# A change to a kernel

A Trainium2 kernel in raw Bass. Each change is traced through the code before it is run; then its result is given, and at the end why.

## The inputs

From the reference program:

~~~python
D_MODEL = 1024
BATCH = 1
SEQ = 512
DEPTH = 2
N_MIXERS = 2
HEAD_DIM = 64
V_DIM = 2 * HEAD_DIM
N_HEADS = D_MODEL // V_DIM
QK_WIDTH = N_HEADS * 2 * HEAD_DIM
V_WIDTH = N_HEADS * V_DIM
ROT_DIM = HEAD_DIM // 4
ROPE_THETA = 500000.0
Q_BLOCK = 128
CONV_WIDTH = 3
CONV_DIM = D_MODEL
D_FF = 4 * D_MODEL
EPS = 1e-6
N_ATTN = (DEPTH + 1) // 2
N_CONV = DEPTH // 2
N_A_LAYERS = DEPTH // 2
N_B_LAYERS = DEPTH - N_A_LAYERS
DN_ALPHA = (2 * DEPTH) ** 0.25
DN_BETA = (8 * DEPTH) ** -0.25
SSD_EXPAND = 2
SSD_D_INNER = SSD_EXPAND * D_MODEL
SSD_HEAD_DIM = 64
SSD_N_HEADS = SSD_D_INNER // SSD_HEAD_DIM
SSD_N_GROUPS = 8
SSD_HEADS_PER_GROUP = SSD_N_HEADS // SSD_N_GROUPS
SSD_D_STATE = 128
SSD_CONV = 4
SSD_CHUNK = 128
SSD_GN = SSD_N_GROUPS * SSD_D_STATE
SSD_CONV_DIM = SSD_D_INNER + 2 * SSD_GN
SSD_IN_DIM = 2 * SSD_D_INNER + 2 * SSD_GN + SSD_N_HEADS
SSD_DT_MIN = 0.001
SSD_DT_MAX = 0.1
MLA_N_HEADS = D_MODEL // 128
MLA_Q_RANK = 384
MLA_KV_RANK = 256
MLA_NOPE = 128
def setup_inputs(seed=0):
    out = dict(first_inputs(seed))
    for name, value in second_inputs(seed + 1).items():
        if name != "x":
            out[name + "_2"] = value
    return out
def setup_inputs(seed=0):
    import zlib
    import numpy as np
    out = dict(_drawn_inputs(seed))
    spreads = {}
    factors = {'attn_lambda_q2': 8.0,
     'norm_mlp_post': 3.092,
     'ssd_conv_b_2': 8.0,
     'ssd_D_2': 8.0,
     'ssd_norm_g_2': 8.0,
     'kv_norm_g_2': 8.0,
     'kv_up_k_2': 3.083,
     'q_down_proj_2': 2.676,
     'q_norm_g_2': 8.0,
     'q_up_proj_2': 2.731,
     'ffn_conv_b_2': 6.678}
    for name, (base, spread) in spreads.items():
        noise = np.random.default_rng([zlib.crc32(name.encode()), seed]).standard_normal(out[name].shape)
        drawn = base * np.exp(spread * noise) if base else spread * noise
        out[name] = __import__('jax').numpy.asarray(drawn.astype(out[name].dtype))
    for name, factor in factors.items():
        out[name] = (out[name] * factor).astype(out[name].dtype)
    return out
~~~

## The kernel

This version passes the check below. Parts that the changes do not touch are left out, as marked.

~~~python
import math
from contextlib import ExitStack, contextmanager
import numpy as np
import concourse.bass as bass
from concourse import mybir
F32 = mybir.dt.float32
F32R = mybir.dt.float32r
I32 = mybir.dt.int32
ACT = mybir.ActivationFunctionType
ALU = mybir.AluOpType
AX_X = mybir.AxisListType.X
P = 128
T = 512
TB = T // P
D = 1024
DT_ = D // P
HEADS = 8
NEG = -float(2 ** 100)
SEED = 8
# ... lines 20 to 23 left out
HALF_ROT = 8
# ... lines 25 to 30 left out
GROUPS = 8
# ... lines 32 to 36 left out
FFN_T = FFN // P
FFN_HALVES = (10, 12)
MLA_NOPE, MLA_ROPE = 128, 64
# ... lines 40 to 47 left out
    at, n = {}, 0
# ... lines 49 to 52 left out
        at[name] = n
# ... lines 54 to 56 left out
    at, n = {}, 0
    for name, k in (("ident", P), ("ones", P), ("rot2", P), ("causal", P), ("mask", P),
                    ("cos", T), ("sin", T)):
        at[name] = n
# ... lines 61 to 65 left out
        self.first = None
# ... lines 67 to 73 left out
        self.slot, self.k, self.width, self.source, self.use, self.freed = slot, k, width, source, use, freed
# ... lines 75 to 77 left out
def program(nc, a, out, sections=SECTIONS):
    ctx = ExitStack()
    V, NV = vector_columns()
    C, NC = constant_columns()
    def sb(name, shape, dt=F32):
        return ctx.enter_context(nc.sbuf_tensor(name, shape, dt))
    xT = sb("xT", [P, DT_, T])
    acc = sb("acc", [P, DT_, T])
# ... lines 86 to 89 left out
    hh = sb("hh", [P, DT_, T], F32R)
    hl = sb("hl", [P, DT_, T], F32R)
# ... lines 92 to 105 left out
    ln = sb("ln", [P, 16])
    ps = ctx.enter_context(nc.psum_tensor("ps", [P, 8, T], F32))
    ident, ones = con[:, C["ident"]:C["ident"] + P], con[:, C["ones"]:C["ones"] + P]
    rot2 = con[:, C["rot2"]:C["rot2"] + P]
    ident_r, mask_r = cr[:, 0:P], cr[:, P:2 * P]
    causal = con[:, C["causal"]:C["causal"] + P].rearrange("p (a t) -> p a t", a=1).to_broadcast([P, 2, P])
    running = nc.dram_tensor("running", (SSD_H, RUN_W), F32, kind="Internal").ap()
    stat4, rstd4, half4 = sm[:, 0:4], sm[:, 4:8], sm[:, 8:12]
    lam = sm[:, 12:13]
    mx, nm, den, inv = sm[:, 16:24], sm[:, 24:32], sm[:, 32:40], sm[:, 40:48]
    oss, ovar, orstd = sm[:, 48:52], sm[:, 52:56], sm[:, 56:60]
    subg = sm[:, 60:61]
# ... lines 118 to 124 stand in the diff
        landed = [new(f"landed{k}") for k in range(RING)]
        hi_done = new("hi_done")
        lo_done = new("lo_done")
        multiplied = new("multiplied")
        gathered = new("gathered")
        sq_sum = new("sq_sum")
        shifted = new("shifted")
        ln_small = new("ln_small")
# ... lines 133 to 137 left out
        cross_stat = new("cross_stat")
        cross_var = new("cross_var")
        cross_rstd = new("cross_rstd")
        cross_bc = new("cross_bc")
# ... lines 142 to 154 left out
        normed = new("normed")
        x_new = new("x_new")
        h_hi = new("h_hi")
        h_lo = new("h_lo")
# ... lines 159 to 239 left out
        z_silu = new("z_silu")
# ... lines 241 to 270 left out
    def v(name, j=0):
        if isinstance(j, int):
            return vec[:, V[name] + j:V[name] + j + 1]
        return vec[:, bass.ds(j + V[name], 1)]
# ... lines 275 to 296 left out
    for section in sections:
# ... lines 298 to 307 left out
        elif section.startswith("mlp"):
            layer = int(section[-1])
# ... lines 310 to 313 left out
        elif section.startswith("ffn"):
            layer = int(section[-1])
# ... lines 316 to 367 left out
        st.first = len(slabs)
# ... lines 369 to 379 left out
    def load_slabs(sp, first, end, behind=None):
        for n, slab in enumerate(slabs[first:end], first):
# ... lines 382 to 385 left out
            to = stg[:, slab.slot, 0:slab.k * slab.width].rearrange("p (k c) -> p k c", k=slab.k)
            width = slab.width // len(slab.source)
            for m, source in enumerate(slab.source):
                sp.dma_start(to[:, :, m * width:(m + 1) * width], source).then_inc(s.landed[slab.slot], 16)
            if behind:
                behind(sp, n)
    class Split:
        def __init__(self):
            self.hi_next = self.lo_next = 0
        def hi(self, act, end):
            while self.hi_next < min(end, len(slabs)):
# ... lines 397 to 399 left out
                act.activation(wh[:, slab.slot, w], stg[:, slab.slot, w], ACT.Copy).then_inc(s.hi_done, 1)
                self.hi_next += 1
        def lo(self, pool, end):
            while self.lo_next < min(end, len(slabs)):
                slab = slabs[self.lo_next]
                pool.wait_ge(s.hi_done, self.lo_next + 1)
                w = slice(0, slab.k * slab.width)
                pool.tensor_tensor(wl[:, slab.slot, w], stg[:, slab.slot, w], wh[:, slab.slot, w].bitcast(F32),
                                   ALU.subtract).then_inc(s.lo_done, 1)
                self.lo_next += 1
    split = Split()
# ... lines 411 to 437 left out
    def multiply_together(pe, st, parts, i, h):
        for pos, _ in parts:
            pe.wait_ge(s.lo_done, st.at(pos, i) + 1)
        for j in range(DT_):
            h.ready(pe, j)
            for pos, po in parts:
                slot, width = slabs[st.at(pos, i)].slot, slabs[st.at(pos, i)].width
                w = slice(j * width, j * width + po.shape[0])
                end = product(pe, po, wh[:, slot, w], wl[:, slot, w], hh[:, j, :], hl[:, j, :], j == 0, j == DT_ - 1)
# ... lines 447 to 452 left out
    def tally(name, n):
        tallies[name] = tallies.get(name, 0) + n
        return tallies[name] - n
    class Dense:
        def __init__(self, st, xh, xl, parts, ready, kind, gather=None, from_parts=False, tail=0):
            self.gather, self.from_parts, self.tail = gather, from_parts, tail
            self.shift = gather == "sums"
            self.st, self.xh, self.xl, self.parts, self.ready, self.kind = st, xh, xl, parts, ready, kind
            self.tiles = len(st.slabs) // parts
            self.ring = 4 if tail else min(self.tiles, 4)
            self.bank = 4 if parts > 1 or (self.tiles > 4 and not tail) else 0
            self.full = DT_ - tail
            self.before = acc_before[0]
# ... lines 466 to 472 stand in the diff
        def order(self):
            return [(n, n // self.tiles, n % self.tiles) for n in range(self.full)]
        early, rows, ahead = 0, {}, False
        def part(self, pe, n, end):
            self.rows = dict(self.rows)
            j0 = self.rows.get(n, 0)
            if j0 == 0:
                pe.wait_ge(s.lo_done, self.st.at(n, 0) + 1)
            slab = slabs[self.st.at(n, 0)]
            for j in range(j0, end):
                w = slice(j * P, (j + 1) * P)
# ... lines 484 to 486 left out
        def begin(self, count, banks, ahead=False):
# ... lines 488 to 509 left out
        def tensor(self, pe):
            st = self.st
            for n, i, t in self.order()[self.early:]:
                if n not in self.rows:
                    pe.wait_ge(s.acc_done, SEED + self.before + self.bank_user(n))
# ... lines 515 to 532 left out
        def scalar(self, act):
# ... lines 534 to 536 left out
            for n, i, t in self.order():
                hi_after(act, st, (t + 1) * self.parts - 1, i)
                if self.gather == "squares":
                    act.wait_ge(s.acc_done, n + (SEED + self.before + 1))
                    act.wait_ge(s.sq_sum, n + (SEED + self.g0))
                    act.activation(tmp[:, 4 + n % 2, :], tile(acc, n), ACT.Square).then_inc(s.acc_sq, 1)
        def shift_sum(self, pe):
# ... lines 544 to 547 left out
            end.then_inc(s.cross_stat, 1)
        def shift_spread(self, pe):
            pe.wait_ge(s.cross_var, self.v0["cross_var"] + 1)
# ... lines 551 to 553 left out
            end.then_inc(s.cross_bc, 1)
        def shift_mean(self, dve):
            dve.wait_ge(s.cross_stat, self.v0["cross_stat"] + 1)
            dve.tensor_scalar(half_mean, ps[:, self.sum_bank, 0:4], 1.0 / (2 * P), None, ALU.mult)\
                .then_inc(s.cross_var, 1)
            dve.wait_ge(s.cross_bc, self.v0["cross_bc"] + 1)
        def shifts(self):
            return (2, 3, 4, 5, 0, 1, 6, 7) if self.ahead else (2, 0, 1, 3, 4, 5, 6, 7)
        def shift_tile(self, dve, n):
# ... lines 563 to 567 left out
            end.then_inc(s.shifted, 1)
        def wait_shift(self, eng, n):
            eng.wait_ge(s.shifted, self.sh0 + self.shifts().index(n) + 1)
# ... lines 571 to 574 left out
        def shifted_square(self, act, n):
            k = self.square_order().index(n)
            if n > 1:
                act.wait_ge(s.acc_done, SEED + self.before + n + 1)
            else:
                self.wait_shift(act, n)
            if self.ahead and k == 0:
                act.wait_ge(s.acc_done, SEED + self.before + TB)
            act.wait_ge(s.sq_sum, SEED + self.g0 + k)
# ... lines 584 to 635 left out
        def shifted_gpsimd(self, pool):
            def low(n):
                lo_after(pool, self.st, (n % self.tiles + 1) * self.parts - 1, n // self.tiles)
# ... lines 639 to 657 left out
        def evict(self, dve, n, po, cols=slice(0, T)):
# ... lines 659 to 666 left out
        def vector(self, dve):
# ... lines 668 to 672 left out
            for j, i, t in self.order():
# ... lines 674 to 683 left out
                if self.gather:
                    dve.wait_ge(s.acc_sq, j + (self.sq0 + 1))
                    src = tmp[:, 4 + j % 2, :]
# ... lines 687 to 692 left out
        def done(self, eng, j):
            eng.wait_ge(s.acc_done, SEED + self.before + j + 1)
    tiles_before = [0]
    hidden_before = [0]
    class Up:
# ... lines 698 to 713 left out
        ahead, more = 4, 2
        first = 4
# ... lines 716 to 749 left out
    def half_columns(half):
        return slice(half * T // 2, (half + 1) * T // 2)
    class Reduction:
# ... lines 753 to 755 left out
        def __init__(self, n, width, eps, bank, bank_in=7, squares=None):
# ... lines 757 to 768 left out
        def stat(self, pe, j):
            pe.wait_ge(s.stat_in, self.q0 + j + 1)
            src = tmp[:, 4 + j % 2, :]
# ... lines 772 to 824 left out
    class Plain:
        gain = None
# ... lines 827 to 830 left out
    class PreNorm:
# ... lines 832 to 854 left out
        def vector(self, dve):
# ... lines 856 to 858 left out
            for j in range(DT_):
                dve.wait_ge(s.h_hi, self.h + j + 1)
                dve.scalar_tensor_tensor(hl[:, j, :], xT[:, j, :], self.g(j), hh[:, j, :].bitcast(F32), ALU.mult,
                                         ALU.subtract).then_inc(s.h_lo, 1)
            for j in range(DT_):
                dve.wait_ge(s.acc_sq, self.sq0 + j + 1)
                dve.wait_ge(s.sq_sum, SEED + self.g0 + j + 1)
                dve.tensor_tensor(gather, gather, ps[:, j % 2, :], ALU.add).then_inc(s.sq_sum, 1)
        def stat(self, pe):
            pe.wait_ge(s.const_in, 8 * 16)
            pe.wait_ge(s.sq_sum, SEED + self.g0 + DT_ + 1)
# ... lines 870 to 872 left out
            end.then_inc(s.cross_stat, 1)
        def variance(self, dve):
            dve.wait_ge(s.cross_stat, self.v0["cross_stat"] + 1)
            dve.tensor_scalar(stat4, ps[:, self.BANK, 0:4], 1.0 / D, None, ALU.mult).then_inc(s.cross_var, 1)
        def spread(self, pe):
            pe.wait_ge(s.cross_rstd, self.v0["cross_rstd"] + 1)
            for b in range(TB):
                end = pe.transpose(ps[:, self.BANK, b * P:(b + 1) * P], rstd4[:, b:b + 1].to_broadcast([P, P]), ident)
            end.then_inc(s.cross_bc, 1)
        def tables(self, dve):
            dve.wait_ge(s.cross_bc, self.v0["cross_bc"] + 1)
# ... lines 884 to 888 left out
        def gpsimd(self, pool):
            split.lo(pool, 3)
            pool.wait_ge(s.cross_var, self.v0["cross_var"] + 1)
            pool.tensor_tensor(rstd4, stat4, half4, ALU.pow).then_inc(s.cross_rstd, 1)
        def ready(self, pe, k):
            pe.wait_ge(s.h_lo, self.h + k + 1)
    class Crossing:
        STAT, SPREAD = (5, 9)
# ... lines 897 to 913 left out
        def number(self, half, n):
            return half * len(self.tail) + n - self.tail[0]
        def tail_products(self, pe, half):
            d = self.dense
            st, cols = d.st, half_columns(half)
# ... lines 919 to 938 left out
        def bank_free(self, pe, half, n):
            d = self.dense
            users = [m + 1 for m in range(d.full) if d.bank_of(m) == self.bank[half, n]]
            pe.wait_ge(s.acc_done, SEED + d.before + max(users, default=1))
            if d.shift and d.parts == 1 and not d.ahead:
                for k in range(d.full - 2, d.full):
                    if self.bank[half, n] == 5 + k % 2:
                        pe.wait_ge(s.sq_sum, SEED + d.g0 + k + 2)
        def head_products(self, pe, half):
            parts = self.next.head(pe)
            cols = half_columns(half)
            if half == 0:
                for k, _ in parts:
                    pe.wait_ge(s.lo_done, k + 1)
            first = self.next.first if half == 1 else len(parts)
            for some in (parts[:first], parts[first:]):
                for j in range(DT_ if some else 0):
                    pe.wait_ge(s.h_lo, self.then.h + half * DT_ + j + 1)
                    for k, po in some:
                        slab = slabs[k]
                        w = slice(j * slab.width, j * slab.width + po.shape[0])
                        end = product(pe, po[:, cols], wh[:, slab.slot, w], wl[:, slab.slot, w], hh[:, j, cols],
                                      hl[:, j, cols], j == 0, j == DT_ - 1)
                        if half == 1 and j == DT_ - 1:
                            end.then_inc(s.multiplied, 1)
                    if some[0] is parts[0]:
                        yield j
                    elif j == 2:
                        self.next.turn_in(pe)
        def tensor(self, pe):
            for _ in self.tail_products(pe, 0):
                pass
# ... lines 971 to 987 stand in the diff
            bank, cols, k = self.bank[half, n], half_columns(half), self.number(half, n)
            act.wait_ge(s.tail_acc, self.e0 + k + 1)
            act.activation(ps[:, bank, cols], acc[:, n, cols], ACT.Square).then_inc(s.acc_sq, 1)
        def scalar(self, act):
            split.hi(act, self.split_at + self.ahead())
            for n in self.tail:
                self.tail_square(act, 0, n)
            for n in self.tail[:-1]:
                self.tail_square(act, 1, n)
            for j in range(DT_):
                self.high(act, 0, j)
                if j == (1 if self.next else 0):
                    self.tail_square(act, 1, DT_ - 1)
            if self.next:
                split.hi(act, self.split_at + self.ahead() + 1)
            for j in range(DT_):
                self.high(act, 1, j)
            if self.next:
                split.hi(act, self.split_at + self.ahead() + self.next.more)
        def ahead(self):
            return self.next.ahead if self.next else 0
        def tail_out(self, dve, half, n):
            d, k = self.dense, self.number(half, n)
            if half == 0:
                dve.wait_ge(s.tail_mm, self.m0 + k + 1)
            else:
                wait_product(dve, d.st, (n % d.tiles + 1) * d.parts - 1, n // d.tiles)
            cols = half_columns(half)
            d.evict(dve, n, ps[:, self.bank[half, n], cols], cols).then_inc(s.tail_acc, 1)
        def tail_sum(self, dve, half, n):
            k, cols = self.number(half, n), half_columns(half)
            dve.wait_ge(s.acc_sq, self.q0 + k + 1)
            dve.wait_ge(s.sq_sum, self.a0 + k)
            room = self.squares[:, cols]
            dve.tensor_tensor(room, room, ps[:, self.bank[half, n], cols], ALU.add).then_inc(s.sq_sum, 1)
        def vector(self, dve):
            for n in self.tail:
# ... lines 1025 to 1039 stand in the diff
                            self.tail_sum(dve, 1, n)
                        self.tail_out(dve, 1, DT_ - 1)
                    if half == 0 and j == total:
# ... lines 1043 to 1051 stand in the diff
            pool.wait_ge(s.cross_var, self.v1 + half + 1)
            pool.tensor_tensor(rstd4[:, b], stat4[:, b], half4[:, b], ALU.pow).then_inc(s.cross_rstd, 1)
        def low(self, eng, half, j):
            cols = half_columns(half)
            eng.wait_ge(s.h_hi, self.then.h + half * DT_ + j + 1)
# ... lines 1057 to 1064 stand in the diff
            pool.wait_ge(s.h_lo, self.then.h + 1)
            for j in range(1, DT_):
                self.low(pool, 0, j)
                if j == 3:
                    self.power(pool, 1)
            split.lo(pool, self.split_at + self.ahead() + 1)
            for j in range(DT_):
                self.low(pool, 1, j)
            split.lo(pool, self.split_at + self.ahead() + self.next.more)
        def done(self, eng, j, half=1):
            eng.wait_ge(s.x_new, self.x + half * DT_ + j + 1)
    class SquareCrossing(Crossing):
        squares = gather
        def __init__(self, gain, layer, dense, then, factor=None):
            super().__init__(gain, layer, dense, then())
            self.factor = factor
            self.s1, self.v1, self.b1 = tally("cross_stat", 2), tally("cross_var", 2), tally("cross_bc", 2)
            self.n = tally("norm", 2 * DT_)
        def stat(self, pe, half):
            bank = self.bank[half, DT_ - 1]
            pe.wait_ge(s.sq_sum, self.a0 + self.number(half, DT_ - 1) + 1)
# ... lines 1086 to 1088 left out
            end.then_inc(s.cross_stat, 1)
        def spread(self, pe, half):
            bank = self.bank[half, DT_ - 1]
            pe.wait_ge(s.cross_rstd, self.r0 + half + 1)
            for b in (2 * half, 2 * half + 1):
                end = pe.transpose(ps[:, bank, b * P:(b + 1) * P], rstd4[:, b:b + 1].to_broadcast([P, P]), ident)
            end.then_inc(s.cross_bc, 1)
        def source(self, j):
            return acc[:, j, :] if self.then.gain else xT[:, j, :]
        def high(self, act, half, j):
            cols = half_columns(half)
# ... lines 1100 to 1109 stand in the diff
            sums = ps[:, self.bank[half, DT_ - 1], half * T // 2 + 2 * half:half * T // 2 + 2 * half + 2]
            if self.factor:
                self.factor.wait_factor(dve)
                dve.scalar_tensor_tensor(stat4[:, b], sums, 1.0 / D, r_four[:, b], ALU.mult,
                                         ALU.add).then_inc(s.cross_var, 1)
            else:
                dve.tensor_scalar(stat4[:, b], sums, 1.0 / D, EPS, ALU.mult, ALU.add).then_inc(s.cross_var, 1)
        def first(self, dve, half, j):
            cols = half_columns(half)
            if j == 0:
                dve.wait_ge(s.cross_bc, self.b1 + half + 1)
            room = ps[:, self.scratch, 256 * (j % 2):256 * (j % 2) + 256]
            dve.scalar_tensor_tensor(room, acc[:, j, cols], v(self.gain, self.layer * DT_ + j),
                                     ps[:, self.bank[half, DT_ - 1], cols], ALU.mult, ALU.mult).then_inc(s.normed, 1)
        def second(self, dve, half, j):
            cols, k = half_columns(half), half * DT_ + j
            room = ps[:, self.scratch, 256 * (j % 2):256 * (j % 2) + 256]
            dve.wait_ge(s.normed, self.n + k + 1)
            dve.tensor_tensor(xT[:, j, cols], xT[:, j, cols], room, ALU.add).then_inc(s.x_new, 1)
    class LayerCrossing(Crossing):
        squares = gather2
        def __init__(self, gain, bias, layer, dense, last=False):
# ... lines 1132 to 1138 stand in the diff
            tally("gathered", dense.summed())
            self.h = 0 if last else self.then.h
        def bank_free(self, pe, half, n):
            super().bank_free(pe, half, n)
            if self.dense.parts == 1 and (half, n) == (1, DT_ - 1):
                pe.wait_ge(s.shifted, self.dense.sh0 + DT_)
        def stat(self, pe, half):
# ... lines 1146 to 1151 stand in the diff
                if src is gather2:
                    pe.wait_ge(s.sq_sum, self.a0 + self.number(half, DT_ - 1) + 1)
                for b in range(2):
                    c = n0 + b * P
# ... lines 1156 to 1182 stand in the diff
        def variance(self, dve, half):
            dve.wait_ge(s.cross_stat, self.s1 + half + 1)
# ... lines 1185 to 1211 stand in the diff
    SCORE = {(c, 3): (c, 0) for c in range(2)} | {(c, 2): (2 + c, 0) for c in range(2)}
    SCORE |= {(c, 0): (2 + c, 384) for c in range(2)} | {(c, 1): (4, 256 * c) for c in range(2)}
    def score_place(h, c, b):
        return (6, 0) if (c, b) == (1, 1) and 0 < h < HEADS - 1 else SCORE[c, b]
    POFF = {0: 0, 1: 128, 2: 384, 3: 768}
    def attended(eng_transpose, src, done):
        for kt in (0, 1, 3, 2):
            bank, off = TRI[kt]
            for b in range(kt, TB):
                end = eng_transpose(ps[:, bank, off + (b - kt) * P:off + (b - kt + 1) * P],
                                    src[:, POFF[b] + kt * P:POFF[b] + (kt + 1) * P], ident)
            if kt != 1:
                end.then_inc(done, 1)
    class DiffAttention:
        V_, Q_, K_, A_ = 8, 9, 10, 11
# ... lines 1227 to 1231 left out
        def project(self, pe, h, c, j0=0):
            multiply(pe, self.st, c, h, ps[:, 5 + c, :], hh, hl, 0, j0=j0)
        def rows(self, pe, h, c, j0, j1):
            number = self.st.at(c, h)
            slot = slabs[number].slot
            pe.wait_ge(s.lo_done, number + 1)
            for j in range(j0, j1):
                w = slice(j * P, (j + 1) * P)
                product(pe, ps[:, 5 + c, :], wh[:, slot, w], wl[:, slot, w], hh[:, j, :], hl[:, j, :], j == 0, False)
# ... lines 1241 to 1285 left out
        def rotate(self, sp, h, c):
# ... lines 1287 to 1289 left out
            else:
                sp.wait_ge(s.sq_sum, SEED + self.h.g0 + 1)
            for base in (0, 64):
                for half in range(2):
                    to, src = (slice(base + x * HALF_ROT, base + (x + 1) * HALF_ROT) for x in (half, 1 - half))
                    sp.dma_start(tmp[to, 3 + c, :], tmp[src, c, :]).then_inc(s.rotated[c], 16)
# ... lines 1296 to 1306 left out
        def tensor(self, pe):
            def norm(j):
# ... lines 1309 to 1355 left out
        def exps(self, act, h):
            for n, b in enumerate(ORDER):
                act.wait_ge(s.negmax, 4 * h + MAXED[b])
                for c in range(2):
                    bank, off = score_place(h, c, b)
                    w = (b + 1) * P
                    act.activation(self.prob[c][:, POFF[b]:POFF[b] + w], ps[:, bank, off:off + w], ACT.Exp,
                                   bias=nm[:, 2 * n + c:2 * n + c + 1], scale=64 ** -0.5,
# ... lines 1364 to 1422 left out
        def softmax(self, dve, h):
# ... lines 1424 to 1432 left out
            for n, b in enumerate(ORDER):
                r = slice(POFF[b], POFF[b] + (b + 1) * P)
                i0, i1 = inv[:, 2 * n:2 * n + 1], inv[:, 2 * n + 1:2 * n + 2]
# ... lines 1436 to 1518 left out
    class ShortConv:
# ... lines 1520 to 1537 left out
        ahead, more = 4, 2
        first = 3
        def head(self, pe):
            return [(self.st.at(n, 0), ps[:, n, :]) for n in range(3)]
        def scalar(self, act):
            for j in range(DT_):
                act.wait_ge(s.stat_used, SEED + self.h.red.s0 + j - 1)
                act.activation(ps[:, 6 + j % 2, :], xT[:, j, :], ACT.Square).then_inc(s.stat_in, 1)
            for i in loop(act, 4):
                for u in range(2):
                    if i == 0 and u == 0:
                        split.hi(act, self.st.at(2, 1))
                        self.h.red.ready(act)
                        act.activation(self.r, ps[:, 7, :], ACT.Copy).then_inc(s.conv_factor, 1)
                        act.activation(self.r_squared, ps[:, 7, :], ACT.Square).then_inc(s.conv_factor, 1)
                    act.wait_ge(s.conv_u, 2 * i + (SEED + u + 1))
                    act.activation(tmp[:, 3 * u + 2, :], tmp[:, 3 * u + 1, :], ACT.Copy,
                                   scale=v("conv_w", 16 + 2 * i + u)).then_inc(s.conv_scaled, 1)
                    hi_after(act, self.st, 3 * u + 1, i)
                    act.wait_ge(s.gated, 2 * i + (SEED + u + 1))
                    act.activation(tile(bh, 2 * i + u), tmp[:, 3 * u, :], ACT.Copy).then_inc(s.hid_hi, 1)
# ... lines 1559 to 1579 left out
        def vector(self, dve):
# ... lines 1581 to 1583 left out
            for i in loop(dve, 4):
                for u in range(2):
# ... lines 1586 to 1604 left out
                    dve.tensor_tensor(tile(bl, 2 * i + u), t0, tile(bh, 2 * i + u).bitcast(F32),
                                      ALU.subtract).then_inc(s.hid_lo, 1)
        def gpsimd(self, pool):
            self.h.red.gpsimd(pool)
            lo_stage(pool, self.st)
    class GatedUp:
        def __init__(self, st, layer, tile0, h):
            self.fresh = tile0 == 0
            self.st, self.w0, self.b0, self.h = st, layer * 3 * 2 * FFN_T + tile0, layer * 2 * FFN_T + tile0, h
            self.before = tally("ffn_bank", 4 * st.iters)
            self.n = tally("ffn_tiles", 2 * st.iters)
# ... lines 1616 to 1622 stand in the diff
        def taps(self, n, tap, i, u):
            return v("ffn_w", 2 * i + (self.w0 + tap * 2 * FFN_T + n * FFN_T + u))
        def tensor(self, pe):
            for i in loop(pe, self.st.iters, int(self.fresh)):
                for t in range(4):
                    pe.wait_ge(s.conv_read, 4 * i + (SEED + self.before + t - 3))
                    multiply(pe, self.st, t, i, ps[:, t, :], hh, hl, 0)
        def scalar(self, act):
            for i in loop(act, self.st.iters):
                for u in range(2):
                    act.wait_ge(s.hid_lo, 2 * i + (self.hid + u - 1))
                    for n in range(2):
                        wait_product(act, self.st, 2 * u + n, i)
                        act.activation(tmp[:, 3 * u + n, :], ps[:, 2 * u + n, :], ACT.Identity,
                                       bias=v("ffn_b", 2 * i + (self.b0 + n * FFN_T + u)),
                                       scale=self.taps(n, 2, i, u)).then_inc(s.ffn_scaled, 1)
                        hi_after(act, self.st, 2 * u + n, i)
                    act.wait_ge(s.conv_read, 4 * i + (SEED + self.before + 2 * u + 1))
                    act.activation(tmp[:, 3 * u + 2, :], tmp[:, 3 * u, :], ACT.Tanh, scale=0.5).then_inc(s.ffn_gate, 1)
                    act.wait_ge(s.ffn_hidden, 2 * i + (self.n + u + 1))
                    act.activation(tile(bh, 2 * i + u), tmp[:, 3 * u + 1, :], ACT.Copy).then_inc(s.hid_hi, 1)
        def vector(self, dve):
            for i in loop(dve, self.st.iters):
                for u in range(2):
# ... lines 1647 to 1660 left out
                    dve.tensor_tensor(tile(bl, 2 * i + u), value, tile(bh, 2 * i + u).bitcast(F32),
                                      ALU.subtract).then_inc(s.hid_lo, 1)
        def gpsimd(self, pool):
            lo_stage(pool, self.st)
    class Latents:
# ... lines 1666 to 1668 left out
        scale = (MLA_NOPE + MLA_ROPE) ** -0.5
# ... lines 1670 to 1676 left out
        def tensor(self, pe):
# ... lines 1678 to 1685 left out
            number = self.st.at(5, 0)
            slab = slabs[number]
            pe.wait_ge(s.lo_done, number + 1)
# ... lines 1689 to 1697 left out
        def spread(self, pe):
            pe.wait_ge(s.cross_rstd, self.v0["cross_rstd"] + 1)
            for b in range(TB):
                end = pe.transpose(ps[:, 6, b * P:(b + 1) * P], rstd4[:, b:b + 1].to_broadcast([P, P]), ident)
            end.then_inc(s.cross_bc, 1)
        def query_sums(self, pe):
            pe.wait_ge(s.cross_var, self.v0["cross_var"] + 1)
# ... lines 1705 to 1709 left out
        ahead, more = 4, 2
        first = 4
        def head(self, pe):
            return [(self.st.at(pos, 0), ps[:, pos, :]) for pos in range(4)]
        def q_high(self, act, j):
            act.activation(hh[:, j, :], ps[:, self.Q_BANK[j], :], ACT.Copy, scale=v("q_g", j)).then_inc(s.kvq_hi, 1)
# ... lines 1716 to 1819 left out
    class LatentAttention:
        QN, QR, KN, A_ = 8, 9, 10, 12
        V_ = (11, 15)
# ... lines 1823 to 1826 left out
        scale = (MLA_NOPE + MLA_ROPE) ** -0.5
# ... lines 1828 to 1838 left out
        def number(self, kind, n):
            st, pos, i = self.weights(kind, n)
            return st.at(pos, i)
# ... lines 1842 to 1849 left out
        def project_value(self, pe, p):
            if p:
                pe.wait_ge(s.m_rope, 3 * p + 1)
            number = self.number("value", p)
# ... lines 1854 to 1936 left out
        def exps(self, act, h):
            for n, b in enumerate((3, 2, 0, 1)):
# ... lines 1939 to 1941 left out
                act.activation(self.prob[:, POFF[b]:POFF[b] + w], ps[:, bank, off:off + w], ACT.Exp,
                               bias=nm[:, n:n + 1], scale=Latents.q_scale[:, b:b + 1],
# ... lines 1944 to 1962 left out
        def value_views(self):
            for n, bank in enumerate(self.V_BANK):
                for e in range(2):
                    src = ps[:, bank, :].rearrange("p (b e c) -> p b e c", b=2, e=2)[:, :, e, :]
                    to = [x[:, self.V_[e], n * 256:(n + 1) * 256].rearrange("p (b c) -> p b c", b=2) for x in (bh, bl)]
# ... lines 1968 to 2016 left out
        def low(self, dve, h, n, t, src):
            dve.wait_ge(s.m_hi, 2 * h + n + 1)
            dve.tensor_tensor(bl[:, t, :], src, bh[:, t, :].bitcast(F32), ALU.subtract).then_inc(s.m_lo, 1)
# ... lines 2020 to 2072 left out
    class StepSizes:
# ... lines 2074 to 2077 left out
        ahead, more = 4, 1
        first = 2
# ... lines 2080 to 2082 left out
        def turn_in(self, pe):
            pe.wait_ge(s.dt_done, 1)
            for r in range(TB):
                end = pe.transpose(ps[:, 5, r * SSD_H:(r + 1) * SSD_H], acc[0:SSD_H, 0, r * P:(r + 1) * P],
                                   ident[0:SSD_H, 0:SSD_H])
            end.then_inc(s.cum_t, 1)
# ... lines 2089 to 2153 left out
    class Ssd:
# ... lines 2155 to 2166 left out
        def project(self, pe, i, pos, ready=None):
# ... lines 2168 to 2172 left out
            elif pos in (1, 2):
                pe.wait_ge(s.z_silu, 2 * j + (SEED + pos - 2))
# ... lines 2175 to 2188 left out
        def spread_sums(self, sp, j, pair):
            for k in (2 * pair, 2 * pair + 1):
# ... lines 2191 to 2195 left out
                sp.dma_start(self.decay[k].rearrange("p a t -> p (a t)")[:, 0:RUN_W],
                             running[h:h + 1, :].to_broadcast([P, RUN_W])).then_inc(s.decay_in[pair], 16)
# ... lines 2198 to 2214 left out
        def group_spread(self, pe, i):
            pe.wait_ge(s.y_rstd, i + self.g0 + 1)
            for b in range(TB):
                end = pe.transpose(ps[:, 7, b * P:(b + 1) * P], orstd[:, b:b + 1].to_broadcast([P, P]), ident)
            end.then_inc(s.y_bc, 1)
        def turn_x(self, pe, i):
            j = i + self.g0
            for c in range(TB):
                for p in range(2):
# ... lines 2224 to 2226 left out
                    end = pe.transpose(ps[:, 3 + c // 2, o:o + P], x[:, c * P:(c + 1) * P], ident)
                if c % 2:
                    end.then_inc(s.x_nat, 1)
        def tensor(self, pe):
            out = self.out.together(pe)
            def fill(steps):
                for _ in range(steps):
                    next(out, None)
            def body(i, group, ahead, norm=False):
                if i + self.g0 == 0:
                    self.project(pe, i + 1, 1)
                if group:
                    self.cb_products(pe, i)
                if ahead and i + self.g0:
                    self.project(pe, i + 1, 0)
                if norm:
                    self.group_spread(pe, i - 1)
                for k in range(HPG):
# ... lines 2245 to 2252 stand in the diff
                    self.turn_x(pe, i + 1)
                    self.project(pe, i + 1, 5)
                if group and ahead:
                    self.group_sums(pe, i)
            if self.i0 == 0:
                self.project(pe, 0, 3)
                self.project(pe, 0, 4, lambda j: self.steps.turn_back(pe) if j == 1 else None)
                self.project(pe, 0, 5)
                self.steps.turn(pe)
# ... lines 2262 to 2273 stand in the diff
                fill(2)
                self.group_spread(pe, 3)
            else:
                self.out.part(pe, 3, 6)
                self.group_sums(pe, 3)
                self.out.part(pe, 4, 3)
                self.group_spread(pe, 3)
                self.out.part(pe, 4, 6)
            fill(DT_)
        def scaled(self, act, i, n):
            j = i + self.g0
            wait_product(act, self.st, n, i - self.i0)
            if j and n == 0:
                act.wait_ge(s.bc_lo, 2 * j - 1)
            elif j and n == 2:
                act.wait_ge(s.sc_silu, 4 * j - 1)
            elif j:
                act.wait_ge(s.z_silu, 2 * j + (SEED + n // 2 - 1))
            act.activation(tmp[:, 1 + n, :], ps[:, self.bank_of(i, n), :], ACT.Identity, bias=self.conv_col(i, n, 4),
                           scale=self.conv_col(i, n, 3)).then_inc(s.sc_scaled, 1)
# ... lines 2294 to 2301 left out
        def bc_high(self, act, i, n):
# ... lines 2303 to 2305 left out
            act.activation(bh[:, self.B_ + n, :], tmp[:, 1 + n, :], ACT.Copy).then_inc(s.bc_hi, 1)
        def z_gates(self, act, i, n):
            wait_product(act, self.st, 4 + n, i - self.i0)
# ... lines 2309 to 2314 left out
        def x_copy(self, act, i):
            for c in range(2):
                act.wait_ge(s.x_nat, 2 * (i + self.g0) + c + 1)
                act.activation(self.x_turned[:, c, :], ps[:, 3 + c, :], ACT.Copy).then_inc(s.x_copied, 1)
        def head_exps(self, act, j, k):
# ... lines 2320 to 2322 left out
            for r in range(TB):
# ... lines 2324 to 2326 left out
                act.activation(e, e, ACT.Exp, bias=neg_cum[:, c:c + 1]).then_inc(s.e_done, 1)
        def y_copy(self, act, i, p):
# ... lines 2329 to 2331 left out
            act.activation(self.y[p], ps[:, 6, :], ACT.Copy).then_inc(s.y_copied, 1)
# ... lines 2333 to 2342 left out
        def y_high(self, act, i):
            for p in range(2):
                act.wait_ge(s.y_norm, 2 * (i + self.g0) + p + 1)
                act.activation(tile(bh, 2 * i + p), self.y[p], ACT.Copy).then_inc(s.y_hi, 1)
# ... lines 2347 to 2622 left out
    class Finish:
        def __init__(self, waits):
            self.waits = waits
        def sync(self, sp):
            for half in range(2):
                cols = half_columns(half)
# ... lines 2629 to 2637 left out
    for n, section in enumerate(sections):
# ... lines 2639 to 2660 left out
        elif section.startswith("mlp"):
            layer = int(section[-1])
            norm = h
            for half in range(2):
                up, down = st_mlp[layer, half]
                hid = hidden_before[0]
                first = add(Up(up, h, norm=half == 0))
# ... lines 2668 to 2673 left out
        elif section.startswith("ffn"):
            layer = int(section[-1])
            for half in range(2):
                up, down = st_ffn[layer, half]
                hid = hidden_before[0]
                first = add(GatedUp(up, layer, half * FFN_HALVES[0], h))
# ... lines 2680 to 2747 left out
    at, n = vector_columns()
# ... lines 2749 to 2777 left out
    at, n = constant_columns()
# ... lines 2779 to 2795 left out
        for half in range(2):
# ... lines 2797 to 2817 left out
~~~

## The check

Each version is built for the chip and then run in the instruction-level simulator with its race detector on. The run must end, and the outputs must be finite and agree with the reference within bounds. A version can fail by a data race, a semaphore race, a deadlock, NaN or inf, wrong values, a read of memory that it has not written, or a refusal by the build. The simulator fills memory that was never written with NaN and refuses most reads of bytes that still belong to an earlier tile. The race detector takes semaphore waits and drains, with what follows from them, as order. Queue order serves between TensorE's matmuls and transposes, except in the row-tile case below; on another engine it does not order a compute instruction's write after an earlier compute instruction's read, whatever the distance. It also counts as data races, when nothing orders them, two engines on one PSUM bank and 32-partition quadrant, reads included; two matmuls from different row tiles of one tiling mode into one bank and quadrant; and two Pool instructions in which different Q7 cores both read or both write the same 16 partitions, the cores being counted from each operand's start partition. A wait on an engine's compute instruction covers its earlier compute instructions. Most reads of SBUF or PSUM bytes last written under another tensor's name are refused, padding included.

## Change 1, to the kernel above

~~~diff
--- before.py
+++ after.py
@@ -118,7 +118,7 @@
     gather, gather2 = cb[:, 2, :], cb[:, 1, :]
     r_two, r_four, r_sum = fac[:, 0:4], fac[:, 4:8], fac[:, 8:12]
     lam2 = sm[:, 61:63]
-    half_mean, shift_left, shift_sq, shift_scaled = (ln[:, 4 * k:4 * k + 4] for k in range(4))
+    half_mean, shift_left, shift_sq = (ln[:, 4 * k:4 * k + 4] for k in range(3))
     def new(name):
         return ctx.enter_context(nc.semaphore(name))
     class s:
@@ -466,7 +466,7 @@
             acc_before[0] += self.full
             if self.shift:
                 self.f0, self.sh0 = next_tally("gathered"), tally("shifted", DT_)
-                self.v0 = {x: tally(x, 3) for x in ("cross_stat", "cross_var", "cross_bc")}
+                self.v0 = {x: tally(x, n) for x, n in (("cross_stat", 3), ("cross_var", 3), ("cross_bc", 5))}
                 self.sum_bank = 3 if parts > 1 else 7
             self.g0 = tally("sq_sum", self.full + 1 + 2 * tail) if gather else 0
             self.sq0 = tally("acc_sq", self.full + 2 * tail) if gather else 0
@@ -971,17 +971,22 @@
             for n, _ in enumerate(self.tail_products(pe, 1)):
                 if n == self.STAT:
                     self.stat(pe, 0)
+                if n == self.STAT + 2:
+                    self.spread_mean(pe, 0)
                 if n == self.SPREAD:
                     self.spread(pe, 0)
             pe.wait_ge(s.acc_done, SEED + self.dense.before + self.dense.full)
             if not self.next:
                 self.stat(pe, 1)
+                self.spread_mean(pe, 1)
                 self.spread(pe, 1)
                 return
             for half in range(2):
                 for j in self.head_products(pe, half):
                     if half == 0 and j == 1:
                         self.stat(pe, 1)
+                    if half == 0 and j == 2:
+                        self.spread_mean(pe, 1)
                     if half == 0 and j == 4:
                         self.spread(pe, 1)
         def tail_square(self, act, half, n):
@@ -1025,15 +1030,19 @@
                 self.tail_out(dve, 0, n)
                 self.tail_sum(dve, 0, n)
             self.variance(dve, 0)
-            self.scaled(dve, 0)
+            for j in range(self.early_firsts):
+                self.first(dve, 0, j)
             for n in self.tail[:-1]:
                 self.tail_out(dve, 1, n)
             for half in range(2):
                 for j in range(DT_):
-                    self.first(dve, half, j)
+                    if half or j >= self.early_firsts:
+                        self.first(dve, half, j)
                     if half == 0 and j == 1 and self.next:
-                        self.low(dve, 0, 0)
+                        self.first_low(dve)
                     self.second(dve, half, j)
+                    if half == 0 and j == 0 and self.next:
+                        self.first_value(dve)
                     out, total, factor = (1, 2, 5) if self.next else (0, 1, 3)
                     if half == 0 and j == out:
                         for n in self.tail[:-1]:
@@ -1043,9 +1052,8 @@
                         self.tail_sum(dve, 1, DT_ - 1)
                     if half == 0 and j == factor:
                         self.variance(dve, 1)
-                if half == 0:
-                    self.scaled(dve, 1)
-        def scaled(self, dve, half):
+        early_firsts = 0
+        def spread_mean(self, pe, half):
             pass
         def power(self, pool, half):
             b = slice(2 * half, 2 * half + 2)
@@ -1057,8 +1065,13 @@
             eng.tensor_tensor(hl[:, j, cols], self.source(j)[:, cols], hh[:, j, cols].bitcast(F32),
                               ALU.subtract).then_inc(s.h_lo, 1)
         def gpsimd(self, pool):
-            split.lo(pool, self.split_at + self.ahead())
-            self.power(pool, 0)
+            if self.dense.ahead:
+                split.lo(pool, self.split_at + self.ahead() - 1)
+                self.power(pool, 0)
+                split.lo(pool, self.split_at + self.ahead())
+            else:
+                split.lo(pool, self.split_at + self.ahead())
+                self.power(pool, 0)
             if not self.next:
                 self.power(pool, 1)
                 return
@@ -1100,10 +1113,23 @@
             act.wait_ge(s.x_new, self.x + half * DT_ + j + 1)
             if self.then.gain:
                 g = v(self.then.gain, self.then.layer * DT_ + j)
+                if half == 0 and j == 0:
+                    act.activation(hh[:, j, cols], xT[:, j, cols], ACT.Copy, scale=g).then_inc(s.h_hi, 1)
+                    return
                 act.activation(hh[:, j, cols], xT[:, j, cols], ACT.Copy, scale=g)
                 act.activation(acc[:, j, cols], xT[:, j, cols], ACT.Copy, scale=g).then_inc(s.h_hi, 1)
             else:
                 act.activation(hh[:, j, cols], xT[:, j, cols], ACT.Copy).then_inc(s.h_hi, 1)
+        def first_value(self, dve):
+            pass
+        def first_low(self, dve):
+            if not self.then.gain:
+                self.low(dve, 0, 0)
+                return
+            cols = half_columns(0)
+            dve.wait_ge(s.h_hi, self.then.h + 1)
+            dve.scalar_tensor_tensor(hl[:, 0, cols], xT[:, 0, cols], v(self.then.gain, self.then.layer * DT_),
+                                     hh[:, 0, cols].bitcast(F32), ALU.mult, ALU.subtract).then_inc(s.h_lo, 1)
         def variance(self, dve, half):
             dve.wait_ge(s.cross_stat, self.s1 + half + 1)
             b = slice(2 * half, 2 * half + 2)
@@ -1132,7 +1158,8 @@
             super().__init__(gain, layer, dense, None if last else Plain())
             self.bias = bias
             self.s1, self.v1, self.b1 = (dense.v0[x] + 1 for x in ("cross_stat", "cross_var", "cross_bc"))
-            self.n, self.l0 = tally("norm", 4 * DT_), tally("ln_small", 6)
+            self.n, self.c0 = tally("norm", 2 * DT_), tally("shifted", 2 * DT_)
+            self.l0 = tally("ln_small", 4)
             self.f1 = dense.f0 + dense.summed()
             if dense.ahead:
                 self.STAT, self.SPREAD = 11, 15
@@ -1146,6 +1173,8 @@
             n0 = half * T // 2
             parts = [(gather, 0)] + [(acc[:, n, :], 0) for n in range(self.dense.summed(), DT_)] + [(gather2, 2)]
             pe.wait_ge(s.gathered, self.f1)
+            if half and self.dense.parts == 1:
+                pe.wait_ge(s.sq_sum, self.a0 + self.number(1, DT_ - 2) + 1)
             for k, (src, to) in enumerate(parts):
                 if k == 1:
                     pe.wait_ge(s.tail_acc, self.e0 + self.number(half, DT_ - 1) + 1)
@@ -1156,27 +1185,44 @@
                     end = pe.matmul(self.sums(half, to + b), src[:, c:c + P], ones[:, 0:1],
                                     start=k == 0 and b == 0, stop=k > len(parts) - 3, skip_group_check=True)
             end.then_inc(s.cross_stat, 1)
+        early_firsts = 2
+        def spread_half(self, pe, half, src, to):
+            for b in range(2):
+                c = 2 * half + b
+                end = pe.transpose(to[:, b * P:(b + 1) * P], src[:, c:c + 1].to_broadcast([P, P]), ident)
+            return end
+        def mean(self, half):
+            bank = self.bank[half, DT_ - 1] if half else 5 if self.dense.parts > 1 else self.bank[0, DT_ - 2]
+            return ps[:, bank, half_columns(1 - half)]
+        def rstd(self, half):
+            return ps[:, self.bank[half, DT_ - 1], half_columns(half)]
+        def spread_mean(self, pe, half):
+            pe.wait_ge(s.ln_small, self.l0 + 2 * half + 1)
+            self.spread_half(pe, half, shift_left, self.mean(half)).then_inc(s.cross_bc, 1)
         def spread(self, pe, half):
-            bank = self.bank[half, DT_ - 1]
-            pe.wait_ge(s.ln_small, self.l0 + 3 * half + 3)
-            for src, at in ((rstd4, half), (shift_scaled, 1 - half)):
-                for b in range(2):
-                    c = 2 * half + b
-                    end = pe.transpose(ps[:, bank, at * T // 2 + b * P:at * T // 2 + (b + 1) * P],
-                                       src[:, c:c + 1].to_broadcast([P, P]), ident)
-            end.then_inc(s.cross_bc, 1)
+            pe.wait_ge(s.cross_rstd, self.r0 + half + 1)
+            self.spread_half(pe, half, rstd4, self.rstd(half)).then_inc(s.cross_bc, 1)
         def sums(self, half, first, count=1):
-            bank, at = 6 if self.dense.parts > 1 else self.bank[0, DT_ - 2] if half else 0, T // 2 + 4 * half + first
+            bank, at = 6 if self.dense.parts > 1 else self.bank[1, DT_ - 2] if half else 0, T // 2 + 4 * half + first
             return ps[:, bank, at:at + count]
         def source(self, j):
             return xT[:, j, :]
         def high(self, act, half, j):
             cols, k = half_columns(half), half * DT_ + j
-            act.wait_ge(s.normed, self.n + 2 * k + 2)
+            act.wait_ge(s.normed, self.n + k + 1)
             g, b = v(self.gain, self.layer * DT_ + j), v(self.bias, self.layer * DT_ + j)
             if self.next:
                 act.activation(hh[:, j, cols], acc[:, j, cols], ACT.Identity, bias=b, scale=g).then_inc(s.h_hi, 1)
+                if k == 0:
+                    return
             act.activation(xT[:, j, cols], acc[:, j, cols], ACT.Identity, bias=b, scale=g).then_inc(s.x_new, 1)
+        def first_value(self, dve):
+            cols = half_columns(0)
+            g, b = v(self.gain, self.layer * DT_), v(self.bias, self.layer * DT_)
+            dve.wait_ge(s.normed, self.n + 1)
+            dve.tensor_scalar(xT[:, 0, cols], acc[:, 0, cols], g, b, ALU.mult, ALU.add).then_inc(s.x_new, 1)
+        def first_low(self, dve):
+            self.low(dve, 0, 0)
         def low(self, eng, half, j):
             self.done(eng, j, half)
             super().low(eng, half, j)
@@ -1185,27 +1231,24 @@
             b = slice(2 * half, 2 * half + 2)
             dve.tensor_scalar(shift_left[:, b], self.sums(half, 0, 2), 1.0 / D, None, ALU.mult)\
                 .then_inc(s.ln_small, 1)
-            dve.wait_ge(s.ln_small, self.l0 + 3 * half + 1)
-            dve.tensor_tensor(shift_sq[:, b], shift_left[:, b], shift_left[:, b], ALU.mult).then_inc(s.ln_small, 1)
-            dve.wait_ge(s.ln_small, self.l0 + 3 * half + 2)
+            dve.wait_ge(s.ln_small, self.l0 + 2 * half + 1)
+            dve.scalar_tensor_tensor(shift_sq[:, b], self.sums(half, 0, 2), 1.0 / D, shift_left[:, b], ALU.mult,
+                                     ALU.mult).then_inc(s.ln_small, 1)
+            dve.wait_ge(s.ln_small, self.l0 + 2 * half + 2)
             dve.scalar_tensor_tensor(stat4[:, b], self.sums(half, 2, 2), 1.0 / D, shift_sq[:, b], ALU.mult,
                                      ALU.subtract).then_inc(s.cross_var, 1)
-        def scaled(self, dve, half):
-            b = slice(2 * half, 2 * half + 2)
-            dve.wait_ge(s.cross_rstd, self.r0 + half + 1)
-            dve.tensor_tensor(shift_scaled[:, b], shift_left[:, b], rstd4[:, b], ALU.mult).then_inc(s.ln_small, 1)
         def first(self, dve, half, j):
-            cols = half_columns(half)
             if j == 0:
-                dve.wait_ge(s.cross_bc, self.b1 + half + 1)
-            m = acc[:, j, cols]
-            dve.tensor_tensor(m, m, ps[:, self.bank[half, DT_ - 1], cols], ALU.mult).then_inc(s.normed, 1)
+                dve.wait_ge(s.cross_bc, self.b1 + (4 if half else 1))
+            m = acc[:, j, half_columns(half)]
+            dve.tensor_tensor(m, m, self.mean(half), ALU.subtract).then_inc(s.shifted, 1)
         def second(self, dve, half, j):
-            cols, k = half_columns(half), half * DT_ + j
-            m = acc[:, j, cols]
-            dve.wait_ge(s.normed, self.n + 2 * k + 1)
-            dve.tensor_tensor(m, m, ps[:, self.bank[half, DT_ - 1], half_columns(1 - half)],
-                              ALU.subtract).then_inc(s.normed, 1)
+            k = half * DT_ + j
+            m = acc[:, j, half_columns(half)]
+            if j == 0:
+                dve.wait_ge(s.cross_bc, self.b1 + 2 * half + 2)
+            dve.wait_ge(s.shifted, self.c0 + k + 1)
+            dve.tensor_tensor(m, m, self.rstd(half), ALU.mult).then_inc(s.normed, 1)
     ORDER = (3, 2, 0, 1)
     SCORED = {3: (1, 2), 2: (5, 6), 0: (5, 6), 1: (8, 8)}
     MAXED = {3: 1, 2: 3, 0: 3, 1: 4}
@@ -1616,7 +1659,9 @@
             self.hid = hidden_before[0]
             hidden_before[0] += 2 * st.iters
         ahead, more = 4, 2
-        first = 4
+        first = 3
+        def turn_in(self, pe):
+            pass
         def head(self, pe):
             pe.wait_ge(s.conv_read, SEED + self.before)
             return [(self.st.at(t, 0), ps[:, t, :]) for t in range(4)]
@@ -2245,8 +2290,12 @@
                     if ahead and (i + self.g0 or k):
                         self.project(pe, i + 1, k + 1)
                     if group and not ahead:
+                        if k == 0:
+                            pe.wait_ge(s.z_silu, SEED + 2 * GROUPS)
                         fill((2, 2, 1, 1)[k])
                     if group:
+                        if self.i0 and i == 0 and k == 1:
+                            self.before.done(pe, DT_ - 1)
                         if k % 2:
                             self.outputs(pe, i, k // 2)
                 if ahead:
@@ -2262,12 +2311,10 @@
                 self.project(pe, 1, 0)
                 self.turn_x(pe, 0)
             else:
-                self.before.done(pe, DT_ - 1)
+                self.before.done(pe, DT_ - 2)
             body(0, True, True)
             for i in loop(pe, 3, 1):
                 body(i, True, True, True)
-            if self.i0:
-                pe.wait_ge(s.z_silu, SEED + 2 * GROUPS)
             body(3, True, self.i0 == 0, True)
             if self.i0 == 0:
                 pe.wait_ge(s.x_copied, 2 * (self.g0 + 4) + 2)
~~~

### Trace

1. The hunks in order.
 - `ln` views: `shift_scaled` dropped, three views of 4 columns remain.
 - `Dense.v0`: `cross_bc` tally 3 to 5.
 - `Crossing.tensor`: `spread_mean` added at `STAT + 2`, in the no-next path, and at `j == 2`.
 - `Crossing.vector`: `scaled` removed; `early_firsts`, `first_low`, `first_value` added.
 - `gpsimd`: power moved before the last split when `dense.ahead`.
 - `SquareCrossing.high`: tile (0,0) skips the `acc` write; `first_low` reads `xT` with the gain.
 - `LayerCrossing`: tallies `norm` 16, `shifted` 16, `ln_small` 4; new banks for the half 0 mean and, with `parts == 1`, the half 1 sums; subtract first, multiply second.
 - `GatedUp`: `first` 3, empty `turn_in`.
 - `Ssd`: a `z_silu` wait moved into `fill` at k 0; `before.done` split into DT_-2 early and DT_-1 later.

2. Counts on `cross_bc`. One dense-level increment comes from `shift_spread`, then the crossing gives mean(0), rstd(0), mean(1), rstd(1): 5 in all. `b1 = v0 + 1`. `first` half 0 waits `b1 + 1` (mean 0). `second` half 0 waits `b1 + 2`. `first` half 1 waits `b1 + 4`, covering both. `second` half 1 waits `b1 + 4`. These agree with PE program order mean0, rstd0, mean1, rstd1.

3. `ln_small`: per half, two increments: shift_left, shift_sq; `stat4` goes to `cross_var`. `spread_mean` waits `l0 + 2*half + 1`, which is shift_left written. Tally 4 matches. `spread` waits `r0 + half + 1` on `cross_rstd`; `rstd4` is written by `power`. Values correct: (x - mean) * rstd, variance E[x²] - mean².

4. `shifted` tally. `Dense` takes `sh0 = tally("shifted", DT_)`, then the crossing takes 16. Increments come from DVE alone: `shift_tile`, then `first`. `bank_free` waits `sh0 + DT_`, unaffected. `c0` is taken after the Dense's tally, because the crossing is constructed from `dense`. Could another Dense with shift be constructed between? The crossing is built on its dense; nothing printed shows one between. With early firsts, `first` runs in order j = 0, 1, then 2 to 7, so k + 1 holds.

5. Early firsts for half 0: tiles `acc[:, 0, 0:256]` and `acc[:, 1, 0:256]` are altered in place before the half 1 tail. Who else reads those columns? `stat(pe, 0)` reads `gather` and `acc[:, n, :]` for n from `dense.summed()`, and it precedes `cross_stat`, on which the chain to `cross_bc` depends. `shifted_square` reads of `acc` feed `sq_sum`, also before `stat(0)`, through the sums. Half 1 reads columns 256 to 511 only. So the early writes are ordered.

6. Does DVE wait on `cross_bc >= b1 + 1` before issuing half 1 `tail_out`, and can PE get there? The PE issues `stat(0)` at n == STAT and `spread_mean(0)` at STAT + 2 within `tail_products(pe, 1)`. If PE's half 1 tail products before that need a bank freed by a DVE half 1 `tail_out`, a cycle results. The half 1 banks come from `bank_free`, which waits on `acc_done`, `sq_sum` of the dense, and for the last tile on `shifted >= sh0 + DT_`; all precede the crossing's DVE phase. The old code already had DVE waiting at `scaled` on `cross_rstd`, which needs `stat(0)`. The new wait asks for PE to progress two yields more. The yields of `tail_products` are among lines left out; its printed parts name no DVE half 1 event. No cycle is shown.

7. With `dense.ahead`, Pool power comes after `split.lo(ahead - 1)`. For half 0 the rstd wait in `second` comes after half 1 `tail_out` of `tail[:-1]`, which needs PE products. PE reaches SPREAD after its wait for `cross_rstd`, needing Pool. `split.lo` waits `hi_done`, and ACT issues those splits at the head of `scalar` up to `split_at + ahead`. `lo` resumes by `lo_next`, so no slab is missed. No cycle.

8. PSUM placement. `rstd(0)` is bank[0,7] columns 0 to 255, as before. `mean(0)` is bank 5 (parts > 1) or bank[0,6], columns 256 to 511. PE writes it at yield STAT + 2 while the half 1 tail uses other banks. Is bank[0,6] equal to some bank of half 1? The map is left out (897 to 913). The old sums for half 1 sat in bank[0,6] at columns 260 onward, and now go to bank[1,6] because mean occupies that place through the half 0 firsts. The new line `if half and self.dense.parts == 1: pe.wait_ge(s.sq_sum, ... number(1, DT_ - 2) + 1)` orders PE's write to bank[1,6] after DVE's `tail_sum` read there. `sums(half 1)` lies at columns 260 to 263; bank[1,6] held squares in columns 256 to 511, which `tail_sum` consumed by then.

9. Is that wait reachable? `tail_sum(1, 6)` runs at j == 1 or 0 of half 0 in DVE, after `first` and `second` of the first tiles. PE's `stat(1)` comes at head yield j == 1, and `k == 2` already waited `number(1, DT_ - 1) + 1`, a later count. So nothing new is demanded, only earlier in the list.

10. Mean(0) bank 5 for parts > 1: PE transposes against DVE `first` reads of bank 5; DVE reads follow `cross_bc`. Afterwards, does the head use bank 5? A LayerCrossing with a `next` is followed by a stage whose head writes banks 0 to 3 (`GatedUp`, `Latents`). `StepSizes.turn_in` writes bank 5, which `first` 2 makes reachable at half 0 or 1; which `next` follows which crossing is partly left out. `turn_in` runs at j == 2 of the `parts[first:]` group, in half 1 for first 3, when DVE has passed half 0 `first` reads: head products of half 1 wait `h_lo`, all of which follow. Closed by `pe.wait_ge(s.h_lo, self.then.h + half * DT_ + j + 1)`.

11. `mean(1)` is bank[1,7] columns 0 to 255 and `rstd(1)` columns 256 to 511 of the same bank, as in the old `spread` layout for half 1. New point: `spread_mean(1)` at head yield j == 2 writes bank[1,7] earlier than rstd. DVE `tail_sum(1, 7)` and ACT's square there precede: `stat(1)` waited on `sq_sum` for number(1,7) + 1, then `ln_small` follows. DVE's `first` half 1 waits `b1 + 4`, so no DVE read coincides with PE's rstd(1) transposes. For half 0, `first` on mean(0)'s bank may run while PE writes rstd(0) in bank[0,7]: different banks, unless bank 5 is bank[0,7] with parts > 1. The code keeps distinct names and mean was moved off that bank deliberately; the map is left out.

12. `variance(1)` DVE at `j == factor` 5 against PE mean: of PE's head steps, DVE at half 0 j up to 5 needs only `stat(1)` at yield j == 1; PE at yield j == 2 waits `ln_small`, set at DVE j == 5. Head products j <= 2 need `h_lo` up to 3, all produced before DVE j == 5. Old `spread` at j == 4 waited similarly. With no next, factor 3; fine.

13. `first_value` at tile 0: DVE waits `normed >= n + 1`, then writes `xT[:, 0, 0:256]` and increments `x_new`. ACT's later tiles also increment `x_new`: (0,1) from ACT waits `normed >= n + 2`, which DVE raises in `second(0, 1)`. DVE issues `first_value` before `second(0, 1)`, but a wait on a DVE instruction covers its earlier ones, so the two engines' increments are ordered. ACT reads `acc` for `hh[0]` concurrently with DVE's read: harmless. Among the prior readers of `xT` tile 0, the dense's residual reads (`evict`), where it makes them, are DVE and finished, covered by `cross_bc`.

14. `first_low` in `LayerCrossing` calls `low(dve, 0, 0)`: `done` waits `x_new >= x + 1`, then `h_hi`. ACT's h_hi for tile 0 waits only `normed`. Ordered. In vector, `first_value` follows `second(0)`, `first_low` comes at j == 1. Good.

15. `SquareCrossing.high` (0,0) with gain: skips `acc[:, 0, 0:256]`. `source(j)` returns `acc` when gain exists; tile (0,0)'s only printed reader is `low`, replaced by `first_low` from `xT`. The result `xT*g - hh` equals the PreNorm form. DVE reads xT after its own `x_new`, through `h_hi`. Closes.

16. `GatedUp` `first` 3: half 0 runs parts[:3], then part 3 over `j` with `h_lo` waits already met, calling `turn_in` at j == 2, now defined. In half 0 `first = len(parts)` as `first = self.next.first if half == 1 else len(parts)`. The `multiplied` increments in half 1 at j == DT_-1: three, then one; order kept. In half 1 bank 3 is now written after the other three banks.

17. `Ssd`: the k == 0 wait `z_silu >= SEED + 16` now applies also for i0 == 0? `group and not ahead`: body(3) has ahead true when i0 == 0, so only the second half waits. `project` of z in body(2) issues earlier; `z_silu` for group 7 needs no PE work in body(3). `before.done` for DT_-2 then DT_-1 at k == 1 before `outputs`: since `k % 2` outputs start at k == 1, bank 6 written by `outputs` follows. The loop body `i == 0` is only in `body(0, ...)`, an int. Other PE writes between, `cb_products` and `project`, use banks 0 to 5; the dense's last tile bank is held by DVE until DT_-1. Whether that bank is outside them rests on lines left out; `bank_of` for full 8, tail 0 is not printed, yet the delayed wait sits directly before bank 6's first use.

18. Forecast: every count resolves and every new operand is legal. The riskiest access is PE's `mean(0)` and half 1 sums placement, closed by the `sq_sum` wait in `stat` and by `cross_bc` at `b1 + 1`. A PSUM conflict through the unseen bank map remains the likeliest failure. The expectation is a pass.

Verdict before the run: it passes the check (chance of passing: 70 in 100).

### Result

The version passed the check. It also gave the right result on a Trainium2 chip.

## Why change 1 passed

A near version failed with a data race:

~~~text
PsumBankConflict: PSUM bank conflict (core 0): PE WRITE(ps) and the earlier DVE READ(ps) both use PSUM bank 6, partitions 0-31, and nothing orders them: the earlier instruction is DVE instruction #1286 and engine PE is only synchronized with DVE instructions through #1285.
Prior Instruction I-8483 : DVE TensorTensor wait:S[sq_sum]>=68 out=[dt.float32@cb_set+768:[[1536, 128], [1, 256]]] in=[dt.float32@cb_set+768:[[1536, 128], [1, 256]], dt.float32@ps_set+3328:[[4096, 128], [1, 256]]] op=AluOpType.add  update:S[sq_sum]++1
[cut]
~~~

From that version to this one:

~~~diff
--- before.py
+++ after.py
@@ -1174,4 +1174,6 @@
             parts = [(gather, 0)] + [(acc[:, n, :], 0) for n in range(self.dense.summed(), DT_)] + [(gather2, 2)]
             pe.wait_ge(s.gathered, self.f1)
+            if half and self.dense.parts == 1:
+                pe.wait_ge(s.sq_sum, self.a0 + self.number(1, DT_ - 2) + 1)
             for k, (src, to) in enumerate(parts):
                 if k == 1:
~~~

The weakest place is `stat(pe, 1)` with `parts == 1`. The change moves the half 1 sums from `self.bank[0, DT_ - 2]` to `self.bank[1, DT_ - 2]`, whose columns 256 to 511 hold the square that `tail_sum(dve, 1, DT_ - 2)` reads.

PE calls `stat(pe, 1)` at `half == 0 and j == 1`. By then the `h_lo` waits cover DVE's `second(dve, 0, 1)`, but the `tail_sum` comes just after it. The wait under `if src is gather2` is too late, because the k 0 matmuls of `gather` write the bank first. The line that closes this is `pe.wait_ge(s.sq_sum, self.a0 + self.number(1, DT_ - 2) + 1)`, placed before the loop.

The near version differs only by lacking that wait. Its message names a DVE add reading `ps_set+3328`, that is 6 * 512 + 256: bank 6 from column 256. PE was synchronized through #1285 and the read is #1286. The PE instruction is cut from the message, so it is likely the first sums matmul.

The rule comes from the message and the check, and the Trainium skill's PSUM page agrees: two engines on one bank and quadrant collide, even on different addresses. The near version on a chip: not run.

The trace in hindsight. Step 8 decided it: it saw the sums move to bank[1,6] and quoted the `sq_sum` wait that orders PE after `tail_sum`.

Step 10 is false at "reachable at half 0 or 1": `turn_in` is reached only in half 1, since half 0 sets `first` to `len(parts)`. Step 16 is false at "half 0 runs parts[:3]": half 0 runs all four parts, and half 1 splits them three and one.

Step 9's "`k == 2`" is a guess: the test is `src is gather2`, whose index depends on the left-out `summed()`.

Steps 6, 8, 11 and 17 rested on the left-out bank map or `tail_products`. The pass settles for the check that the doubted banks do not conflict and that no cycle forms.

To carry over. When a change moves a matmul result into a PSUM bank that another engine still reads, check that a wait for that read precedes the first matmul of the group, since a wait later in the same loop leaves the earlier writes unordered.
